# A change to a kernel

A Trainium2 kernel in raw Bass. Each change is traced through the code before it is run; then its result is given, and at the end why.

## The inputs

From the reference program:

~~~python
D_MODEL = 1024
BATCH = 1
SEQ = 1024
DEPTH = 2
DEC_BATCH = 1
DEC_SEQ = 512
PAST_LEN = 128
GRID_W = 64
Q_BLOCK = 128
EPS = 1e-6
ROPE_THETA = 10000.0
NEG_INF = -1e30
A_HEADS = 8
A_HEAD_DIM = 64
DILATED_CONFIGS = ((128, 1), (512, 4), (2048, 16))
MLA_HEADS = 8
MLA_Q_RANK = 256
MLA_KV_RANK = 128
MLA_NOPE_DIM = 64
MLA_ROPE_DIM = 32
MLA_V_DIM = 64
C_HEADS = 16
C_KV_HEADS = 4
C_HEAD_DIM = 64
A_WIDTH = A_HEADS * A_HEAD_DIM
B_WIDTH = MLA_HEADS * MLA_V_DIM
AB_WIDTH = A_WIDTH + B_WIDTH
SPLIT_AB = list(np.cumsum([A_WIDTH, A_WIDTH, A_WIDTH, MLA_Q_RANK, MLA_KV_RANK, MLA_ROPE_DIM]))
IN_AB = 3 * A_WIDTH + MLA_Q_RANK + MLA_KV_RANK + MLA_ROPE_DIM + AB_WIDTH
C_WIDTH = C_HEADS * C_HEAD_DIM
C_KV_WIDTH = C_KV_HEADS * C_HEAD_DIM
SPLIT_C = list(np.cumsum([C_WIDTH, C_KV_WIDTH, C_KV_WIDTH]))
IN_C = C_WIDTH + 2 * C_KV_WIDTH + C_WIDTH
N_EVEN_LAYERS = (DEPTH + 1) // 2
N_ODD_LAYERS = DEPTH // 2
kernel_name = "hybrid_dilated_mla_axial_gqa_encoder"
def setup_inputs(seed: int = 0) -> dict:
    key = jax.random.key(seed)
    ks = jax.random.split(key, 16)
    def w(k, shape, fan_in):
        return jax.random.normal(k, shape, jnp.float32) * (fan_in ** -0.5)
    def gain(k, shape):
        return 1.0 + 0.05 * jax.random.normal(k, shape, jnp.float32)
    return {
        "x_prompt": jax.random.normal(ks[0], (BATCH, SEQ, D_MODEL), jnp.float32),
        "x_sample": jax.random.normal(ks[1], (DEC_BATCH, DEC_SEQ, D_MODEL), jnp.float32),
        "norm_pre": gain(ks[2], (DEPTH, D_MODEL)),
        "norm_post": gain(ks[3], (DEPTH, D_MODEL)),
        "w_in_ab": w(ks[4], (N_EVEN_LAYERS, D_MODEL, IN_AB), D_MODEL),
        "mla_q_norm": gain(ks[5], (N_EVEN_LAYERS, MLA_Q_RANK)),
        "w_uq": w(ks[6], (N_EVEN_LAYERS, MLA_Q_RANK, MLA_HEADS * (MLA_NOPE_DIM + MLA_ROPE_DIM)), MLA_Q_RANK),
        "mla_kv_norm": gain(ks[7], (N_EVEN_LAYERS, MLA_KV_RANK)),
        "w_ukv": w(ks[8], (N_EVEN_LAYERS, MLA_KV_RANK, MLA_HEADS * (MLA_NOPE_DIM + MLA_V_DIM)), MLA_KV_RANK),
        "w_out_ab": w(ks[9], (N_EVEN_LAYERS, AB_WIDTH, D_MODEL), AB_WIDTH),
        "w_in_c": w(ks[10], (N_ODD_LAYERS, D_MODEL, IN_C), D_MODEL),
        "c_q_norm": gain(ks[11], (N_ODD_LAYERS, C_HEAD_DIM)),
        "c_k_norm": gain(ks[12], (N_ODD_LAYERS, C_HEAD_DIM)),
        "w_out_c": w(ks[13], (N_ODD_LAYERS, C_WIDTH, D_MODEL), C_WIDTH),
    }
def setup_inputs(seed=0):
    import zlib
    import numpy as np
    out = dict(_drawn_inputs(seed))
    spreads = {}
    factors = {'mla_q_norm': 3.33}
    for name, (base, spread) in spreads.items():
        noise = np.random.default_rng([zlib.crc32(name.encode()), seed]).standard_normal(out[name].shape)
        drawn = base * np.exp(spread * noise) if base else spread * noise
        out[name] = __import__('jax').numpy.asarray(drawn.astype(out[name].dtype))
    for name, factor in factors.items():
        out[name] = (out[name] * factor).astype(out[name].dtype)
    return out
~~~

## The kernel

This version passes the check below. Parts that the changes do not touch are left out, as marked.

~~~python
from contextlib import ExitStack
import concourse.bass as bass
from concourse import mybir
F32 = mybir.dt.float32
F32R = mybir.dt.float32r
ALU = mybir.AluOpType
ACT = mybir.ActivationFunctionType
AX_X = mybir.AxisListType.X
P = 128
D = 1024
KT = D // P
SEQ, DEC = 1024, 512
T = SEQ + DEC
CH = 512
NC = T // CH
TT = T // P
EPS = 1e-6
HD = 64
ROPE = 32
BW = 1920
AUG = 8
SWAP16 = [(i + 16) % 32 for i in range(32)]
def ds(start, size):
    return bass.ds(start, size)
def wait_count(eng, sem, value):
    if isinstance(value, int) and value <= 0:
        return
    eng.wait_ge(sem, value)
# ... lines 29 to 38 left out
class Arena:
    def __init__(self, nc):
        self.nc, self.sems = nc, []
    def sem(self, name):
        self.sems.append(self.nc.alloc_semaphore(name=name))
        return self.sems[-1]
# ... lines 45 to 48 left out
    def scope(self):
        return Scope(self.nc)
class Scope(ExitStack):
# ... lines 52 to 54 left out
    def sb(self, name, shape, dtype=F32):
        return self.enter_context(self.nc.sbuf_tensor(name, shape, dtype))
    def both(self, name, shape):
        offset = (self.nc.sbuf_base + 31) // 32 * 32
        plain = self.sb(name, shape)
        return plain, self.nc.alloc_sbuf_tensor_at(f"{name}_r", shape, F32R, offset=offset)
    def banks(self, name, count):
        return self.enter_context(self.nc.psum_tensor(name, [P, count * CH], F32))
def project(nc, ar, tag, x, rstd, tiles, gain, groups, values, consts, src=None, tabs=None):
    XH, XF, XL = x
    ones, epst, arrays = consts
    x_in = [ar.sem(f"{tag}_x_in{c}") for c in range(NC)]
    x_sq, x_sum, x_sd, x_rstd, x_h, x_hi = (ar.sem(f"{tag}_x_{n}") for n in ("sq", "sum", "sd", "rstd", "h", "hi"))
    x_lo_v, x_lo_p = ar.sem(f"{tag}_x_lo_v"), ar.sem(f"{tag}_x_lo_p")
    NT = sum(g[2] for g in groups)
    raw_in = [ar.sem(f"{tag}_w_in{i}") for i in range(2)]
    w_scaled, w_hi, w_ready = ar.sem(f"{tag}_w_scaled"), ar.sem(f"{tag}_w_hi"), ar.sem(f"{tag}_w_ready")
    acc_ready = ar.sem(f"{tag}_acc_ready")
    acc_read = {g[1]: ar.sem(f"{tag}_acc_read{g[1]}") for g in groups}
    acc_read[NT] = ar.sem(f"{tag}_acc_read_v")
    v_used = ar.sem(f"{tag}_v_used")
    hi_ready = ar.sem(f"{tag}_hi_ready")
    stored = [ar.sem(f"{tag}_stored{i}") for i in range(3)]
    g_exp, g_one, g_rcp = ar.sem(f"{tag}_g_exp"), ar.sem(f"{tag}_g_one"), ar.sem(f"{tag}_g_rcp")
    has_qk = any(g[0] == "qk" for g in groups)
    if has_qk:
        q_raw, q_sum, q_sd, q_rstd = (ar.sem(f"{tag}_q_{x}") for x in ("raw", "sum", "sd", "rstd"))
        q_sw, q_cos, q_sin, q_rot, q_done, q_lo, q_seen = (
            ar.sem(f"{tag}_q_{x}") for x in ("sw", "cos", "sin", "rot", "done", "lo", "seen"))
    hi0, qk0, nh, nq = {}, {}, 0, 0
    for kind, t0, nt, _ in groups:
        hi0[t0], qk0[t0] = nh, nq
# ... lines 87 to 92 stand in the diff
        wg = sc.sb(f"{tag}_wg", [P, D])
        wh = [sc.sb(f"{tag}_wh{i}", [P, D], F32R) for i in range(2)]
        wl = [sc.sb(f"{tag}_wl{i}", [P, D], F32R) for i in range(2)]
        sh, sl, ta, tb = ([sc.sb(f"{tag}_{n}{i}", [P, CH]) for i in range(3)] for n in ("sh", "sl", "ta", "tb"))
        if src is not None:
# ... lines 98 to 109 left out
        bank = [acc[:, i * CH:(i + 1) * CH] for i in range(6)]
        sums = [ssb[:, i * CH:(i + 1) * CH] for i in range(2)]
        block = sc.enter_context(nc.Block())
        def cols(c):
            return slice(c * CH, (c + 1) * CH)
# ... lines 115 to 121 left out
        def _(sp):
# ... lines 123 to 137 left out
            for kind, t0, nt, opt in groups:
                final = t0 + nt == NT
                def pair(i, first, last):
                    for b in range(2):
                        tl = i * 2 + b
# ... lines 143 to 149 stand in the diff
                            else:
                                sp.wait_ge(acc_read[t0], tl * 3 + (c + 1))
# ... lines 152 to 158 stand in the diff
            nhd = values["heads"]
            def store_half(half):
                for i in range(6 * half, 6 * half + 6):
                    sp.wait_ge(acc_read[NT], i + 1)
                    for part, stage in (("hi", sh), ("lo", sl)):
                        sp.dma_start(values[part].rearrange("h p i d -> p h i d")[:, :, i, :],
                                     stage[i % 3][:, 0:nhd * HD].rearrange("p (h d) -> p h d", d=HD)
                                     ).then_inc(stored[i % 3], 16)
            for u in range(VU):
                b = (NT + u) % 2
                sp.wait_ge(w_ready, NT + u - 1)
                sp.dma_start(raw[b][:, 0:W], values["w"][u % (VU // 2)]).then_inc(raw_in[b], 16)
                if u == VU // 2 + 1:
# ... lines 172 to 178 stand in the diff
                def v(x):
                    return x[:, 0:w].rearrange("p (k n) -> p k n", k=g.shape[1])
                gb = g.unsqueeze(2).to_broadcast([P, g.shape[1], w // g.shape[1]])
                pool.wait_ge(raw_in[b], counts[1])
                wait_count(pool, free_sem, counts[0])
                nc.gpsimd.tensor_tensor(v(wh[b]), v(raw[b]), gb, ALU.mult).then_inc(w_hi, 1)
                wait_count(pool, w_ready, t)
                nc.gpsimd.tensor_tensor(v(wg), v(raw[b]), gb, ALU.mult).then_inc(w_scaled, 1)
# ... lines 187 to 191 left out
            lo = x_split(pool, x_lo_p, nc.gpsimd, 1)
# ... lines 193 to 197 left out
            for kind, t0, nt, opt in groups:
                final = t0 + nt == NT
                def pair(i, first, last):
                    for b in range(2):
                        tl = i * 2 + b
# ... lines 203 to 205 left out
                        for c in range(NC if kind == "qk" else 0):
                            m = tl * 3 + (qk0[t0] + c)
                            pc = slice((c * CH) % SEQ, (c * CH) % SEQ + CH)
                            pool.wait_ge(q_sw, m + 1)
                            nc.gpsimd.tensor_tensor(ta[c][:], ta[c][:], tabs[opt["cos"]][1][:, pc], ALU.mult
                                                    ).then_inc(q_cos, 1)
                            nc.gpsimd.tensor_tensor(tb[c][:], tb[c][:], tabs[opt["sin"]][1][:, pc], ALU.mult
                                                    ).then_inc(q_sin, 1)
                steps(pool, nt // 2, pair)
            for u in range(VU):
                W = values["w"].shape[2]
# ... lines 217 to 225 left out
        def _(pe):
# ... lines 227 to 275 left out
            W = values["w"].shape[2] // 2
# ... lines 277 to 295 left out
        def _(act):
# ... lines 297 to 318 left out
            for kind, t0, nt, opt in groups:
                scale = opt.get("scale", 1.0)
                if kind == "gate" and nq:
                    act.wait_ge(q_lo, nq)
                def sd(m, slot):
# ... lines 324 to 327 left out
                def hi(m, c, uses, nhi):
                    act.wait_ge(q_done, m + 1)
                    wait_count(act, stored[c], uses)
                    nc.scalar.activation(sh[c][:].bitcast(F32R), ta[c][:], ACT.Copy).then_inc(hi_ready, 1)
                def pair(i, first, last):
                    for b in range(2):
                        tl = i * 2 + b
                        t = tl + t0
                        for c in range(NC):
# ... lines 337 to 347 stand in the diff
                                wait_count(act, g_rcp, tl * 3 + (c - 2))
                                nc.scalar.activation(ta[c][:], products, ACT.Exp, scale=-1.0).then_inc(g_exp, 1)
                            elif kind == "qk":
                                wait_count(act, q_lo, m - 2)
                                nc.scalar.activation(ta[c][:], products, ACT.Copy).then_inc(q_raw, 1)
# ... lines 353 to 360 left out
                    if kind == "qk" and last:
                        mm = qk0[t0] + 3 * nt
                        sd(mm - 1, 1)
                        hi(mm - 2, 1, (t0 + nt - 1) * 32, mm - 2)
                        hi(mm - 1, 2, (t0 + nt - 1) * 32, mm - 1)
                steps(act, nt // 2, pair)
# ... lines 367 to 373 stand in the diff
        def _(dve):
            lo_tile = x_split(dve, x_lo_v, nc.vector, 0)
            for c in range(NC):
                if src is not None:
                    dve.wait_ge(x_in[c], 16)
                    dve.wait_ge(x_sd, c + 1)
                    nc.vector.reciprocal(rstd[:, cols(c)], rstd[:, cols(c)]).then_inc(x_rstd, 1)
# ... lines 381 to 391 left out
            for kind, t0, nt, opt in groups:
                scale = opt.get("scale", 1.0)
# ... lines 394 to 402 left out
                def lo(m, c):
                    dve.wait_ge(hi_ready, hi0[t0] - qk0[t0] + m + 1)
                    dve.wait_ge(q_done, m + 1)
                    nc.vector.tensor_tensor(sl[c][:].bitcast(F32R), ta[c][:], sh[c][:], ALU.subtract
                                            ).then_inc(q_lo, 1)
                def pair(i, first, last):
                    for b in range(2):
                        tl = i * 2 + b
                        t = tl + t0
                        for c in range(NC):
                            products = bank[3 * b + c]
                            m = tl * 3 + (qk0[t0] + c)
                            if kind == "split":
                                dve.wait_ge(hi_ready, tl * 3 + (hi0[t0] + c + 1))
                                nc.vector.scalar_tensor_tensor(out=sl[c][:].bitcast(F32R), in0=products, scalar=scale,
                                                               in1=sh[c][:], op0=ALU.mult, op1=ALU.subtract
                                                               ).then_inc(acc_read[t0], 1)
                            elif kind == "gate":
                                g = tl * 3 + (c + 1)
                                dve.wait_ge(g_exp, g)
                                nc.vector.tensor_scalar(ta[c][:], ta[c][:], 1.0, None, ALU.add).then_inc(g_one, 1)
# ... lines 424 to 430 stand in the diff
                                wait_apart(dve, q_raw, m + 1, q_seen)
                                nc.vector.stream_shuffle(tb[c][:], ta[c][:], SWAP16).then_inc(q_sw, 1)
                                if not (first and lag < 2):
                                    lo(m - 2, (c - 2) % 3)
                                if not (first and lag < 1):
                                    norm_rope(m - 1, (c - 1) % 3, (lag - 1) % 2)
                    if kind == "qk" and last:
                        mm = qk0[t0] + 3 * nt
# ... lines 439 to 441 left out
                if kind in ("split", "gate", "qk"):
                    steps(dve, nt // 2, pair)
            for i in range(TT):
                W = values["w"].shape[2] // 2
# ... lines 446 to 481 stand in the diff
        sums = [ssb[:, i * CH:(i + 1) * CH] for i in range(2)]
# ... lines 483 to 658 stand in the diff
    NP, NS = SEQ // P, DEC // P
    LAG = 3
    NU = 2 * NP + NS
    MAXES = {3: (0, 1), 4: (2, 3), 5: (4, 5, 6), 6: (7, 8, 9), 7: (10, 11, 12), 8: (13, 14, 15),
# ... lines 663 to 683 left out
    with ar.scope() as sc:
        KS = P if stacked else KQ
        Q1 = [sc.sb(f"{tag}_Q1{i}", [P, T], F32R) for i in range(2)]
        K2 = [sc.sb(f"{tag}_K2{i}", [P, T], F32R) for i in range(2)]
        Q3 = [sc.sb(f"{tag}_Q3{i}", [P, T], F32R) for i in range(2)]
# ... lines 689 to 695 left out
        MH = sc.sb(f"{tag}_MH", [P, NP, 2])
        M = sc.sb(f"{tag}_M", [P, 2 * AUG])
# ... lines 698 to 708 left out
        SM = sc.banks(f"{tag}_SM", 2)
        OP = sc.banks(f"{tag}_OP", 2)
# ... lines 711 to 982 left out
def output_projection(nc, ar, l, S, A, Y, rstd_next, gpost, ones, epst, xin, xout):
# ... lines 984 to 986 left out
    NB = 5
# ... lines 988 to 991 left out
    w_hi, w_lo = ar.sem(f"{tag}_w_hi"), ar.sem(f"{tag}_w_lo")
# ... lines 993 to 999 left out
    sum_ready, sd_ready = ar.sem(f"{tag}_sum_ready"), ar.sem(f"{tag}_sd_ready")
    rstd_ready, next_ready = ar.sem(f"{tag}_rstd_ready"), ar.sem(f"{tag}_next_ready")
# ... lines 1002 to 1006 left out
    with ar.scope() as sc:
        WH = sc.sb(f"{tag}_WH", [P, KT, D], F32R)
        WF, WL = sc.both(f"{tag}_WL", [P, KT, D])
        XH = [sc.sb(f"{tag}_XH{i}", [P, KT, CH], F32R) for i in range(2)]
        EF, ER = sc.both(f"{tag}_extra", [P, KT, CH])
        G = [sc.sb(f"{tag}_G{i}", [P, CH]) for i in range(2)]
        R = [sc.sb(f"{tag}_res{i}", [P, CH]) for i in range(2)]
        sq = [sc.sb(f"{tag}_sq{i}", [P, CH]) for i in range(2)]
# ... lines 1015 to 1023 left out
        sums = sc.banks(f"{tag}_sums", 1)
        block = sc.enter_context(nc.Block())
        def cols(c):
            return slice(c * CH, (c + 1) * CH)
# ... lines 1028 to 1189 left out
        def _(dve):
# ... lines 1191 to 1199 left out
            for period, t, g, a, p, x in stages():
# ... lines 1201 to 1229 left out
                if a is not None and t > 0:
                    dve.wait_ge(y_sq, a * KT + t + 1)
                    wait_count(dve, y_added, a * (KT - 1) + t - 1)
                    nc.vector.tensor_tensor(sq_sum[:], sq_sum[:], sq[t % 2][:], ALU.add).then_inc(y_added, 1)
def build_trunk(nc, A):
    ar = Arena(nc)
    def scratch(name, shape):
        return nc.dram_tensor(name, shape, F32, kind="Internal").ap()
    S = {"O": scratch("att_out", [32 * HD, T]),
         "Z": scratch("att_den", [32, T]),
# ... lines 1240 to 1250 stand in the diff
        ones = sc.sb("ones", [P, P])
        epst = sc.sb("epst", [P, 1])
        gpre = [sc.sb(f"gpre{l}", [P, KT]) for l in range(2)]
        gpost = [sc.sb(f"gpost{l}", [P, KT]) for l in range(2)]
# ... lines 1255 to 1268 stand in the diff
            return S[name, part][ds(h, 1), :, :, :].rearrange("a p i d -> (a p) i d")
        def load_v(name, h, B):
            return [(B["VH"][:, :, 0:HD], values_of(name, "hi", h)), (B["VL"][:, :, 0:HD], values_of(name, "lo", h))]
        attention(nc, ar, "a", A, 8, 2,
                  lambda h, i, j, B: [(B["Q1"][0:HD, :], per_head("qA", "hi", h, HD)),
                                      (B["Q1"][HD:P, :], per_head("qA", "hi", h, HD)),
                                      (B["K2"][0:HD, :], per_head("kA", "hi", h, HD)),
                                      (B["K2"][HD:P, :], per_head("kA", "lo", h, HD))],
                  lambda h, i, j, B: [(B["Q3"][0:HD, :], per_head("qA", "lo", h, HD)),
# ... lines 1278 to 1290 stand in the diff
            rstd = s1.sb("rstd1", [P, T])
            output_projection(nc, ar, 0, S, A, Y, rstd, gpost[0], ones, epst, A["xT"], S["X1"])
            project(nc, ar, "p1", (s1.sb("XH1", [P, KT, T], F32R), *Y), rstd, A["w_tiles1"], gpre[1],
                    [("qk", 0, 8, {"hi": S["qC", "hi"], "lo": S["qC", "lo"], "cos": "cos_q", "sin": "sin_q"}),
# ... lines 1295 to 1347 left out
def kernel(x_prompt, x_sample, norm_pre, norm_post, w_in_ab, mla_q_norm, w_uq, mla_kv_norm, w_ukv,
# ... lines 1349 to 1353 left out
        return w.reshape(KT, P, -1, P).transpose(2, 1, 0, 3).reshape(-1, P, D)
    def value_units(w):
        return w.reshape(KT // 2, 2, P, -1).transpose(0, 2, 1, 3).reshape(KT // 2, P, -1)
    def columns(g):
# ... lines 1358 to 1365 stand in the diff
    arrays = {
        "xT": np.concatenate([np.asarray(x_prompt)[0].T, np.asarray(x_sample)[0].T], axis=1),
# ... lines 1368 to 1374 stand in the diff
        "g_lat": np.concatenate([columns(np.asarray(mla_q_norm)[0]), columns(np.asarray(mla_kv_norm)[0])], axis=1),
        "g_heads": np.stack([np.concatenate([g, g]) for g in (gq, gq[swap], gk, gk[swap])], axis=1),
    }
    arrays.update(shape_constants())
    arrays = {k: np.ascontiguousarray(v) for k, v in arrays.items()}
    nc = bacc.Bacc("TRN2", target_bir_lowering=False, num_devices=1)
    A = {k: nc.dram_tensor(f"in_{k}", v.shape, mybir.dt.from_np(v.dtype), kind="ExternalInput").ap()
         for k, v in arrays.items()}
    A["yT"] = nc.dram_tensor("yT", (D, T), F32, kind="ExternalOutput").ap()
# ... lines 1384 to 1387 left out
~~~

## The check

Each version is built for the chip and then run in the instruction-level simulator with its race detector on. The run must end, and the outputs must be finite and agree with the reference within bounds. A version can fail by a data race, a semaphore race, a deadlock, NaN or inf, wrong values, a read of memory that it has not written, or a refusal by the build. The simulator fills memory that was never written with NaN and refuses most reads of bytes that still belong to an earlier tile.

## Change 1, to the kernel above

~~~diff
--- before.py
+++ after.py
@@ -87,6 +87,7 @@
         nh += 3 * nt if kind in ("split", "qk") else 0
         nq += 3 * nt if kind == "qk" else 0
     vhi0 = nh
+    K = sum(g[2] for g in groups if g[0] == "keep")
     VU = KT
     with ar.scope() as sc:
         raw = [sc.sb(f"{tag}_raw{i}", [P, D]) for i in range(2)]
@@ -143,7 +144,7 @@
                         t = tl + t0
                         if not (final and last):
                             load(t + 2, b)
-                        for c in range(NC):
+                        for c in range(NC if kind != "keep" else 0):
                             rows = ds(tl * P, P)
                             if kind == "qk":
                                 sp.wait_ge(q_lo, tl * 3 + (qk0[t0] + c + 1))
@@ -152,7 +153,7 @@
                             if kind in ("split", "qk"):
                                 sp.dma_start(opt["hi"][rows, cols(c)], sh[c][:]).then_inc(stored[c], 16)
                                 sp.dma_start(opt["lo"][rows, cols(c)], sl[c][:]).then_inc(stored[c], 16)
-                            elif kind in ("raw", "gate"):
+                            else:
                                 sp.dma_start(opt["out"][rows, cols(c)], sh[c][:]).then_inc(stored[c], 32)
                 steps(sp, nt // 2, pair)
             W = values["w"].shape[2]
@@ -172,7 +173,7 @@
                     store_half(0)
             store_half(1)
             for c in range(3):
-                sp.wait_ge(stored[c], 32 * (NT + TT // 3))
+                sp.wait_ge(stored[c], 32 * (NT - K + TT // 3))
         @block.gpsimd
         def _(pool):
             def split(t, b, w, g, counts, free_sem=acc_ready):
@@ -337,11 +338,11 @@
                             products = bank[3 * b + c]
                             act.wait_ge(acc_ready, t * 3 + (c + 1))
                             m = tl * 3 + (qk0[t0] + c)
-                            if kind == "raw":
-                                wait_count(act, stored[c], t * 32)
-                                nc.scalar.activation(sh[c][:], products, ACT.Copy).then_inc(acc_read[t0], 1)
+                            if kind == "keep":
+                                nc.scalar.activation(opt["out"][:, ds(tl, 1), cols(c)].rearrange("p a n -> p (a n)"),
+                                                     products, ACT.Copy).then_inc(acc_read[t0], 1)
                             elif kind == "split":
-                                wait_count(act, stored[c], t * 32)
+                                wait_count(act, stored[c], (t - K) * 32)
                                 nc.scalar.activation(sh[c][:].bitcast(F32R), products, ACT.Copy, scale=scale
                                                      ).then_inc(hi_ready, 1)
                             elif kind == "gate":
@@ -367,7 +368,7 @@
             for i in range(TT):
                 W = values["w"].shape[2] // 2
                 act.wait_ge(acc_ready, 3 * NT + i + 1)
-                act.wait_ge(stored[i % 3], 32 * (NT + i // 3))
+                act.wait_ge(stored[i % 3], 32 * (NT - K + i // 3))
                 nc.scalar.activation(sh[i % 3][:, 0:W].bitcast(F32R), bank[i % 6][:, 0:W], ACT.Copy
                                      ).then_inc(hi_ready, 1)
         @block.vector
@@ -424,7 +425,7 @@
                                 dve.wait_ge(g_one, g)
                                 nc.vector.reciprocal(tb[c][:], ta[c][:]).then_inc(g_rcp, 1)
                                 dve.wait_ge(g_rcp, g)
-                                wait_count(dve, stored[c], t * 32)
+                                wait_count(dve, stored[c], (t - K) * 32)
                                 nc.vector.tensor_tensor(sh[c][:], products, tb[c][:], ALU.mult).then_inc(acc_read[t0], 1)
                             elif kind == "qk":
                                 lag = 3 * b + c
@@ -446,36 +447,43 @@
                 dve.wait_ge(hi_ready, vhi0 + i + 1)
                 nc.vector.tensor_tensor(sl[i % 3][:, 0:W].bitcast(F32R), bank[i % 6][:, 0:W],
                                         sh[i % 3][:, 0:W], ALU.subtract).then_inc(acc_read[NT], 1)
-def latent_projections(nc, ar, S, A, ones, epst):
+def latent_projections(nc, ar, S, A, latent, ones, epst):
     scale = float(HD + ROPE) ** -0.5
-    W3 = [("q", h, c) for h in range(8) for c in range(NC)] + [("k", j, c) for j in range(4) for c in range(NC)] \
-        + [("v", i, 0) for i in range(TT)]
-    units = [("r", 0, c) for c in range(NC)] + W3
-    lat_in = [ar.sem(f"l_in{c}") for c in range(NC)]
+    chunk_units = [[("r", 0, c), ("R", 0, c), ("R", 1, c)] + [("q", j, c) for j in range(4)]
+                   + [("k", j, c) for j in range(4)] + [("v", 4 * c + j, c) for j in range(4)] for c in range(NC)]
+    units = sum(chunk_units, [])
+    n_units = len(units)
+    products = [u for u in range(n_units) if units[u][0] != "r"]
+    ropes = [u for u in range(n_units) if units[u][0] in "rR"]
+    finish_order = []
+    for u in range(n_units + 2):
+        if u < n_units and u not in ropes:
+            finish_order.append(u)
+        if u - 2 in ropes:
+            finish_order.append(u - 2)
+    place = {u: i for i, u in enumerate(finish_order)}
+    NST = 4
     w_in, tab_in = ar.sem("l_w_in"), ar.sem("l_tab_in")
     sq_ready, sum_ready, sd_ready, rstd_ready = (ar.sem(f"l_{x}") for x in ("sq", "sum", "sd", "rstd"))
     n_ready, n_hi, n_lo = ar.sem("l_n"), ar.sem("l_n_hi"), ar.sem("l_n_lo")
-    w_mul, w_hi, w_lo = ar.sem("l_w_mul"), ar.sem("l_w_hi"), ar.sem("l_w_lo")
+    w_mul, w_lo = ar.sem("l_w_mul"), ar.sem("l_w_lo")
     mm_done, u_raw, u_sw, u_cos, u_sin, u_rot, u_hi, u_lo = (
         ar.sem(f"l_u_{x}") for x in ("mm", "raw", "sw", "cos", "sin", "rot", "hi", "lo"))
-    stored = [ar.sem(f"l_stored{i}") for i in range(3)]
-    roped = {u: sum(x[0] in "qr" for x in units[:u]) for u in range(len(units) + 1)}
+    stored = [ar.sem(f"l_stored{i}") for i in range(NST)]
+    LF, LR = latent
     with ar.scope() as sc:
-        L = sc.sb("l_L", [P, 4, T])
-        CH_ = sc.sb("l_ch", [P, 3, T], F32R)
-        CL_ = sc.sb("l_cl", [P, 3, T], F32R)
+        LH = sc.sb("l_high", [P, 3, T], F32R)
         wr = sc.sb("l_wr", [P, 2560])
         wh = sc.sb("l_wh", [P, 2560], F32R)
         wl = sc.sb("l_wl", [P, 2560], F32R)
         g = sc.sb("l_g", [P, 3])
         cos, sin = sc.sb("l_cos", [P, SEQ]), sc.sb("l_sin", [P, SEQ])
         sq = [sc.sb(f"l_sq{i}", [P, CH]) for i in range(2)]
-        sd = sc.sb("l_sd", [P, 2, CH])
-        nt_ = [sc.sb(f"l_nt{i}", [P, CH]) for i in range(2)]
+        sd = [sc.sb(f"l_sd{i}", [P, 2, CH]) for i in range(2)]
         ta = [sc.sb(f"l_ta{i}", [P, CH]) for i in range(3)]
         tb = [sc.sb(f"l_tb{i}", [P, CH]) for i in range(3)]
-        sh = [sc.sb(f"l_sh{i}", [P, CH]) for i in range(3)]
-        sl = [sc.sb(f"l_sl{i}", [P, CH]) for i in range(3)]
+        sh = [sc.sb(f"l_sh{i}", [P, CH]) for i in range(NST)]
+        sl = [sc.sb(f"l_sl{i}", [P, CH]) for i in range(NST)]
         acc = sc.banks("l_acc", 6)
         ssb = sc.banks("l_ssb", 2)
         bank = [acc[:, i * CH:(i + 1) * CH] for i in range(6)]
@@ -483,176 +491,225 @@
         block = sc.enter_context(nc.Block())
         def cols(c):
             return slice(c * CH, (c + 1) * CH)
-        def rows(kind):
-            return {"q": slice(0, 96), "k": slice(0, P), "v": slice(0, P), "r": slice(64, 96)}[kind]
+        def rows(u):
+            return slice(0, ROPE if units[u][0] == "r" else P)
+        def bank_of(u):
+            return bank[products.index(u) % 6]
+        parts = ((0, 2), (2, 1))
         @block.sync
         def _(sp):
-            for c in range(NC):
-                sp.dma_start(L[:, :, cols(c)], S["latent"].rearrange("(k p) t -> p k t", p=P)[:, :, cols(c)]
-                             ).then_inc(lat_in[c], 16)
             sp.dma_start(wr[:, 0:1536].rearrange("p (k n) -> p k n", k=2),
                          A["w_uq"].rearrange("(k p) n -> p k n", p=P)).then_inc(w_in, 16)
             sp.dma_start(wr[:, 1536:2560], A["w_ukv"]).then_inc(w_in, 16)
             sp.dma_start(g[:], A["g_lat"]).then_inc(w_in, 16)
             sp.dma_start(cos[:], A["cosB"]).then_inc(tab_in, 16)
             sp.dma_start(sin[:], A["sinB"]).then_inc(tab_in, 16)
-            for u, (kind, j, c) in enumerate(units):
-                sp.wait_ge(u_lo, u + 1)
-                s = u % 3
+            for i, u in enumerate(finish_order):
+                kind, j, c = units[u]
+                sp.wait_ge(u_lo, i + 1)
+                s = i % NST
                 for part, st in (("hi", sh), ("lo", sl)):
-                    if kind == "q":
-                        dst, src = S["qB", part][j * 96:(j + 1) * 96, cols(c)], st[s][0:96, :]
-                    elif kind == "k":
-                        dst, src = S["kB", part][j * P:(j + 1) * P, cols(c)], st[s][:]
-                    elif kind == "r":
-                        dst, src = S["krB", part][:, cols(c)], st[s][64:96, :]
+                    src = st[s][rows(u), :]
+                    if kind == "v":
+                        dst = S["vB", part].rearrange("h p i d -> p h i d")[:, :, j, :]
+                        src = src.rearrange("p (h d) -> p h d", d=HD)
                     else:
-                        dst = S["vB", part].rearrange("h p i d -> p h i d")[:, :, j, :]
-                        src = st[s][:].rearrange("p (h d) -> p h d", d=HD)
+                        n = ROPE if kind == "r" else P
+                        name = {"q": "qB", "R": "qrB", "k": "kB", "r": "krB"}[kind]
+                        dst = S[name, part][j * n:(j + 1) * n, cols(c)]
                     sp.dma_start(dst, src).then_inc(stored[s], 16)
-            for s in range(3):
-                sp.wait_ge(stored[s], 32 * len(range(s, len(units), 3)))
-        parts = ((0, 2), (2, 1))
+            for s in range(NST):
+                sp.wait_ge(stored[s], 32 * len(range(s, n_units, NST)))
         @block.gpsimd
         def _(pool):
+            def weights(c0, c1, gb, shape, done):
+                def v(x):
+                    return x[:, c0:c1].rearrange("p (k n) -> p k n", k=shape)
+                for i, out in enumerate((wh, wr)):
+                    nc.gpsimd.tensor_tensor(v(out), v(wr), gb, ALU.mult).then_inc(w_mul, 1)
+                pool.wait_ge(w_mul, 2 * done)
+                nc.gpsimd.tensor_tensor(wl[:, c0:c1], wr[:, c0:c1], wh[:, c0:c1].bitcast(F32), ALU.subtract
+                                        ).then_inc(w_lo, 1)
+            def low_parts(c):
+                for k in range(3):
+                    pool.wait_ge(n_hi, 3 * c + k + 1)
+                    nc.gpsimd.tensor_tensor(LR[:, k, cols(c)], LF[:, k, cols(c)], LH[:, k, cols(c)].bitcast(F32),
+                                            ALU.subtract).then_inc(n_lo, 1)
+                pool.wait_ge(n_lo, 3 * c + 3)
+            def rope(c):
+                for u in ropes:
+                    if units[u][2] != c:
+                        continue
+                    i, r = ropes.index(u), rows(u)
+                    s, pc = i % 3, slice((c * CH) % SEQ, (c * CH) % SEQ + CH)
+                    pool.wait_ge(u_sw, i + 1)
+                    wait_count(pool, u_sin, i)
+                    nc.gpsimd.tensor_tensor(ta[s][r, :], ta[s][r, :], cos[r, pc], ALU.mult).then_inc(u_cos, 1)
+                    nc.gpsimd.tensor_tensor(tb[s][r, :], tb[s][r, :], sin[r, pc], ALU.mult).then_inc(u_sin, 1)
+                pool.wait_ge(u_sin, 3 * c + 3)
             pool.wait_ge(w_in, 48)
-            gb = g[:, 0:2].unsqueeze(2).to_broadcast([P, 2, 768])
-            for out in (wh, wr):
-                nc.gpsimd.tensor_tensor(out[:, 0:1536].rearrange("p (k n) -> p k n", k=2),
-                                        wr[:, 0:1536].rearrange("p (k n) -> p k n", k=2), gb, ALU.mult
-                                        ).then_inc(w_mul, 1)
-                nc.gpsimd.tensor_tensor(out[:, 1536:2560], wr[:, 1536:2560], g[:, 2:3].to_broadcast([P, 1024]),
-                                        ALU.mult).then_inc(w_mul, 1)
-            pool.wait_ge(w_mul, 4)
-            nc.gpsimd.tensor_tensor(wl[:], wr[:], wh[:].bitcast(F32), ALU.subtract).then_inc(w_lo, 1)
-            pool.wait_ge(w_lo, 1)
+            weights(0, 1536, g[:, 0:2].unsqueeze(2).to_broadcast([P, 2, 768]), 2, 1)
+            low_parts(0)
+            weights(1536, 2560, g[:, 2:3].unsqueeze(2).to_broadcast([P, 1, 1024]), 1, 2)
+            pool.wait_ge(w_lo, 2)
+            low_parts(1)
             pool.wait_ge(tab_in, 32)
-            for u, (kind, j, c) in enumerate(units):
-                if kind in "qr":
-                    s, k = u % 3, roped[u]
-                    pc = slice((c * CH) % SEQ, (c * CH) % SEQ + CH)
-                    pool.wait_ge(u_sw, k + 1)
-                    nc.gpsimd.tensor_tensor(ta[s][64:96, :], ta[s][64:96, :], cos[64:96, pc], ALU.mult
-                                            ).then_inc(u_cos, 1)
-                    nc.gpsimd.tensor_tensor(tb[s][64:96, :], tb[s][64:96, :], sin[64:96, pc], ALU.mult
-                                            ).then_inc(u_sin, 1)
+            rope(0)
+            low_parts(2)
+            rope(1)
+            rope(2)
         @block.tensor
         def _(pe):
-            n = 0
-            for c in range(NC):
+            def statistics(c):
+                n = 3 * c
                 for q, (k0, nk) in enumerate(parts):
-                    x = 2 * c + q
-                    wait_count(pe, sd_ready, x - 1)
+                    wait_count(pe, sd_ready, 2 * c + q - 1)
                     for k in range(nk):
                         pe.wait_ge(sq_ready, n + 1)
                         nc.tensor.matmul(sums[q], ones[:], sq[n % 2][:], start=(k == 0), stop=(k == nk - 1)
                                          ).then_inc(sum_ready, 1)
                         n += 1
-            pe.wait_ge(w_lo, 1)
-            pe.wait_ge(n_lo, 9)
-            for w, (kind, j, c) in enumerate(W3):
-                u = w + 3
-                wait_count(pe, u_raw, u - 5)
-                b = bank[w % 6]
-                if kind == "q":
+            def unit(u):
+                kind, j, c = units[u]
+                w = products.index(u)
+                if w >= 6:
+                    before = products[w - 6]
+                    if before in ropes:
+                        pe.wait_ge(u_raw, ropes.index(before) + 1)
+                    else:
+                        pe.wait_ge(u_lo, place[before] + 1)
+                out = bank_of(u)
+                if kind in "qR":
                     for k in range(2):
-                        ws = slice(k * 768 + j * 96, k * 768 + (j + 1) * 96)
-                        for i, (a, x) in enumerate(((wh, CH_), (wh, CL_), (wl, CH_))):
-                            mm = nc.tensor.matmul(b[0:96, :], a[:, ws], x[:, k, cols(c)],
+                        o = k * 768 + (512 if kind == "R" else 0) + j * P
+                        for i, (a, x) in enumerate(((wh, LH), (wh, LR), (wl, LH))):
+                            mm = nc.tensor.matmul(out, a[:, o:o + P], x[:, k, cols(c)],
                                                   start=(k == 0 and i == 0), stop=(k == 1 and i == 2))
                 elif kind == "k":
                     ws = slice(1536 + j * P, 1536 + (j + 1) * P)
-                    for i, (a, x) in enumerate(((wh, CH_), (wh, CL_), (wl, CH_))):
-                        mm = nc.tensor.matmul(b, a[:, ws], x[:, 2, cols(c)], start=(i == 0), stop=(i == 2))
+                    for i, (a, x) in enumerate(((wh, LH), (wh, LR), (wl, LH))):
+                        mm = nc.tensor.matmul(out, a[:, ws], x[:, 2, cols(c)], start=(i == 0), stop=(i == 2))
                 else:
                     tok = slice(j * P, (j + 1) * P)
-                    for i, (x, a) in enumerate(((CH_, wh), (CL_, wh), (CH_, wl))):
-                        mm = nc.tensor.matmul(b, x[:, 2, tok], a[:, 2048:2560], start=(i == 0), stop=(i == 2))
+                    for i, (x, a) in enumerate(((LH, wh), (LR, wh), (LH, wl))):
+                        mm = nc.tensor.matmul(out, x[:, 2, tok], a[:, 2048:2560], start=(i == 0), stop=(i == 2))
                 mm.then_inc(mm_done, 1)
+            def chunk(c):
+                if c == 0:
+                    pe.wait_ge(w_lo, 1)
+                pe.wait_ge(n_lo, 3 * c + 3)
+                for u in range(n_units):
+                    if units[u][2] == c and units[u][0] != "r":
+                        if units[u] == ("k", 0, 0):
+                            pe.wait_ge(w_lo, 2)
+                        unit(u)
+            statistics(0)
+            statistics(1)
+            chunk(0)
+            statistics(2)
+            chunk(1)
+            chunk(2)
         @block.scalar
         def _(act):
-            n = m = 0
-            for c in range(NC):
-                act.wait_ge(lat_in[c], 16)
-                for q, (k0, nk) in enumerate(parts):
-                    for k in range(k0, k0 + nk):
-                        wait_count(act, sum_ready, n - 1)
-                        nc.scalar.activation(sq[n % 2][:], L[:, k, cols(c)], ACT.Square).then_inc(sq_ready, 1)
-                        n += 1
+            def statistics(c):
+                for k in range(3):
+                    n = 3 * c + k
+                    wait_count(act, sum_ready, n - 1)
+                    nc.scalar.activation(sq[n % 2][:], LF[:, k, cols(c)], ACT.Square).then_inc(sq_ready, 1)
                 for q, (k0, nk) in enumerate(parts):
                     act.wait_ge(sum_ready, 3 * c + k0 + nk)
-                    wait_count(act, n_ready, 3 * c)
-                    nc.scalar.activation(sd[:, q, :], sums[q], ACT.Sqrt, bias=epst[:], scale=1.0 / (nk * P)
+                    wait_count(act, n_ready, 3 * (c - 1))
+                    nc.scalar.activation(sd[c % 2][:, q, :], sums[q], ACT.Sqrt, bias=epst[:], scale=1.0 / (nk * P)
                                          ).then_inc(sd_ready, 1)
+            def high_parts(c):
                 for k in range(3):
-                    act.wait_ge(n_ready, m + 1)
-                    nc.scalar.activation(CH_[:, k, cols(c)], nt_[m % 2][:], ACT.Copy).then_inc(n_hi, 1)
-                    m += 1
-            def hi(u):
-                kind, s = units[u][0], u % 3
-                if kind in "qr":
-                    act.wait_ge(u_rot, roped[u] + 1)
-                wait_count(act, stored[s], 32 * (u // 3))
-                act.wait_ge(u_raw, u + 1)
-                nc.scalar.activation(sh[s][rows(kind), :].bitcast(F32R), ta[s][rows(kind), :], ACT.Copy
-                                     ).then_inc(u_hi, 1)
-            for u, (kind, j, c) in enumerate(units):
-                s = u % 3
-                wait_count(act, u_lo, u - 2)
-                if kind == "r":
-                    nc.scalar.activation(ta[s][64:96, :], L[64:96, 3, cols(c)], ACT.Copy).then_inc(u_raw, 1)
+                    act.wait_ge(n_ready, 3 * c + k + 1)
+                    nc.scalar.activation(LH[:, k, cols(c)], LF[:, k, cols(c)], ACT.Copy).then_inc(n_hi, 1)
+            def finish(u):
+                i = place[u]
+                wait_count(act, stored[i % NST], 32 * (i // NST))
+                if u in ropes:
+                    act.wait_ge(u_rot, ropes.index(u) + 1)
+                    src = ta[ropes.index(u) % 3][rows(u), :]
                 else:
-                    act.wait_ge(mm_done, u - 2)
-                    nc.scalar.activation(ta[s][rows(kind), :], bank[(u - 3) % 6][rows(kind), :], ACT.Copy,
-                                         scale=scale if kind == "q" else 1.0).then_inc(u_raw, 1)
-                if u >= 2:
-                    hi(u - 2)
-            hi(len(units) - 2)
-            hi(len(units) - 1)
+                    act.wait_ge(mm_done, products.index(u) + 1)
+                    src = bank_of(u)
+                nc.scalar.activation(sh[i % NST][rows(u), :].bitcast(F32R), src, ACT.Copy,
+                                     scale=scale if units[u][0] == "q" else 1.0).then_inc(u_hi, 1)
+            def chunk(c):
+                for u in range(n_units):
+                    if units[u][2] == c:
+                        if u in ropes:
+                            i = ropes.index(u)
+                            if i >= 3:
+                                act.wait_ge(u_lo, place[ropes[i - 3]] + 1)
+                            if units[u][0] == "r":
+                                nc.scalar.activation(ta[i % 3][0:ROPE, :], LF[0:ROPE, 3, cols(c)], ACT.Copy
+                                                     ).then_inc(u_raw, 1)
+                            else:
+                                act.wait_ge(mm_done, products.index(u) + 1)
+                                nc.scalar.activation(ta[i % 3][:], bank_of(u), ACT.Copy, scale=scale
+                                                     ).then_inc(u_raw, 1)
+                        else:
+                            finish(u)
+                        if u - 2 in ropes:
+                            finish(u - 2)
+            statistics(0)
+            statistics(1)
+            high_parts(0)
+            high_parts(1)
+            chunk(0)
+            statistics(2)
+            high_parts(2)
+            chunk(1)
+            chunk(2)
         @block.vector
         def _(dve):
-            m = 0
-            for c in range(NC):
-                dve.wait_ge(lat_in[c], 16)
+            def normalise(c):
                 dve.wait_ge(sd_ready, 2 * c + 2)
-                nc.vector.reciprocal(sd[:, 0, :], sd[:, 0, :]).then_inc(rstd_ready, 1)
-                nc.vector.reciprocal(sd[:, 1, :], sd[:, 1, :]).then_inc(rstd_ready, 1)
+                s = sd[c % 2]
+                nc.vector.reciprocal(s[:, 0, :], s[:, 0, :]).then_inc(rstd_ready, 1)
+                nc.vector.reciprocal(s[:, 1, :], s[:, 1, :]).then_inc(rstd_ready, 1)
                 dve.wait_ge(rstd_ready, 2 * c + 2)
                 for k in range(3):
-                    wait_count(dve, n_lo, m - 1)
-                    nc.vector.tensor_tensor(nt_[m % 2][:], L[:, k, cols(c)], sd[:, k // 2, :], ALU.mult
+                    nc.vector.tensor_tensor(LF[:, k, cols(c)], LF[:, k, cols(c)], s[:, k // 2, :], ALU.mult
                                             ).then_inc(n_ready, 1)
-                    dve.wait_ge(n_hi, m + 1)
-                    dve.wait_ge(n_ready, m + 1)
-                    nc.vector.tensor_tensor(CL_[:, k, cols(c)], nt_[m % 2][:], CH_[:, k, cols(c)].bitcast(F32),
-                                            ALU.subtract).then_inc(n_lo, 1)
-                    m += 1
-            def rot(u):
-                kind, s = units[u][0], u % 3
-                if kind in "qr":
-                    dve.wait_ge(u_cos, roped[u] + 1)
-                    dve.wait_ge(u_sin, roped[u] + 1)
-                    nc.vector.tensor_tensor(ta[s][64:96, :], ta[s][64:96, :], tb[s][64:96, :], ALU.add
-                                            ).then_inc(u_rot, 1)
-            def lo(u):
-                kind, s = units[u][0], u % 3
-                dve.wait_ge(u_hi, u + 1)
-                if kind in "qr":
-                    dve.wait_ge(u_rot, roped[u] + 1)
-                r = rows(kind)
-                nc.vector.tensor_tensor(sl[s][r, :].bitcast(F32R), ta[s][r, :], sh[s][r, :], ALU.subtract
-                                        ).then_inc(u_lo, 1)
-            for u, (kind, j, c) in enumerate(units):
-                if kind in "qr":
-                    dve.wait_ge(u_raw, u + 1)
-                    nc.vector.stream_shuffle(tb[u % 3][64:96, :], ta[u % 3][64:96, :], SWAP16).then_inc(u_sw, 1)
-                if u >= 1:
-                    rot(u - 1)
-                if u >= 2:
-                    lo(u - 2)
-            rot(len(units) - 1)
-            lo(len(units) - 2)
-            lo(len(units) - 1)
+            def rotate(u):
+                i = ropes.index(u)
+                r, s = rows(u), i % 3
+                dve.wait_ge(u_cos, i + 1)
+                dve.wait_ge(u_sin, i + 1)
+                nc.vector.tensor_tensor(ta[s][r, :], ta[s][r, :], tb[s][r, :], ALU.add).then_inc(u_rot, 1)
+            def finish(u):
+                i, r = place[u], rows(u)
+                dve.wait_ge(u_hi, i + 1)
+                out, hi = sl[i % NST][r, :].bitcast(F32R), sh[i % NST][r, :]
+                if u in ropes:
+                    dve.wait_ge(u_rot, ropes.index(u) + 1)
+                    nc.vector.tensor_tensor(out, ta[ropes.index(u) % 3][r, :], hi, ALU.subtract).then_inc(u_lo, 1)
+                else:
+                    nc.vector.scalar_tensor_tensor(out=out, in0=bank_of(u), in1=hi, op0=ALU.mult, op1=ALU.subtract,
+                                                   scalar=scale if units[u][0] == "q" else 1.0).then_inc(u_lo, 1)
+            def chunk(c):
+                for u in range(n_units):
+                    if units[u][2] == c:
+                        if u in ropes:
+                            i = ropes.index(u)
+                            r = rows(u)
+                            dve.wait_ge(u_raw, i + 1)
+                            nc.vector.stream_shuffle(tb[i % 3][r, :], ta[i % 3][r, :], SWAP16).then_inc(u_sw, 1)
+                        if u - 1 in ropes:
+                            rotate(u - 1)
+                        if u not in ropes:
+                            finish(u)
+                        if u - 2 in ropes:
+                            finish(u - 2)
+            normalise(0)
+            normalise(1)
+            chunk(0)
+            normalise(2)
+            chunk(1)
+            chunk(2)
 def attention(nc, ar, tag, A, heads, unroll, load_a, load_b, n_a, n_b, KQ, o_head0, S, biased=False):
     stacked = KQ == HD
     KA = KQ + AUG
@@ -1240,11 +1297,10 @@
          ("RZ", "hi"): scratch("att_rden_hi", [32, T]),
          ("RZ", "lo"): scratch("att_rden_lo", [32, T]),
          "X1": scratch("x_mid", [D, T]),
-         "latent": scratch("latent", [4 * P, T]),
          "gate0": scratch("silu_gate0", [D, T]), "gate1": scratch("silu_gate1", [D, T])}
     for part in ("hi", "lo"):
         for name, shape in (("qA", [512, T]), ("kA", [512, T]), ("vA", [8, P, TT, HD]),
-                            ("qB", [8 * 96, T]), ("kB", [512, T]), ("krB", [ROPE, T]), ("vB", [8, P, TT, HD]),
+                            ("qB", [512, T]), ("qrB", [256, T]), ("kB", [512, T]), ("krB", [ROPE, T]), ("vB", [8, P, TT, HD]),
                             ("qC", [1024, T]), ("kC", [256, T]), ("vC", [4, P, TT, HD])):
             S[name, part] = scratch(f"{name}_{part}", shape)
     with ar.scope() as sc:
@@ -1255,14 +1311,17 @@
         set_up(nc, ar, ones, epst, gpre, gpost, A)
         consts = (ones, epst, A)
         with ar.scope() as s1:
-            XH = s1.sb("XH0", [P, KT, T], F32R)
-            project(nc, ar, "p0", (XH, *s1.both("XL0", [P, KT, T])), s1.sb("rstd0", [P, T]), A["w_tiles0"], gpre[0],
-                    [("split", 0, 4, {"hi": S["qA", "hi"], "lo": S["qA", "lo"], "scale": HD ** -0.5}),
-                     ("split", 4, 4, {"hi": S["kA", "hi"], "lo": S["kA", "lo"]}),
-                     ("raw", 8, 4, {"out": S["latent"]}),
-                     ("gate", 12, 8, {"out": S["gate0"]})],
-                    {"w": A["wv0"], "heads": 8, "hi": S["vA", "hi"], "lo": S["vA", "lo"]}, consts, src=A["xT"])
-        latent_projections(nc, ar, S, A, ones, epst)
+            latent = s1.both("latent", [P, 4, T])
+            with ar.scope() as s2:
+                XH = s2.sb("XH0", [P, KT, T], F32R)
+                project(nc, ar, "p0", (XH, *s2.both("XL0", [P, KT, T])), s2.sb("rstd0", [P, T]), A["w_tiles0"],
+                        gpre[0],
+                        [("keep", 0, 4, {"out": latent[0]}),
+                         ("split", 4, 4, {"hi": S["qA", "hi"], "lo": S["qA", "lo"], "scale": HD ** -0.5}),
+                         ("split", 8, 4, {"hi": S["kA", "hi"], "lo": S["kA", "lo"]}),
+                         ("gate", 12, 8, {"out": S["gate0"]})],
+                        {"w": A["wv0"], "heads": 8, "hi": S["vA", "hi"], "lo": S["vA", "lo"]}, consts, src=A["xT"])
+            latent_projections(nc, ar, S, A, latent, ones, epst)
         def per_head(name, part, h, n):
             return S[name, part][ds(h * n, n), :]
         def values_of(name, part, h):
@@ -1278,13 +1337,15 @@
                                       (B["K3"][0:HD, :], per_head("kA", "hi", h, HD))] + load_v("vA", h, B),
                   4, 4, HD, 0, S, biased=True)
         attention(nc, ar, "b", A, 8, 2,
-                  lambda h, i, j, B: [(B["Q1"][0:96, :], per_head("qB", "hi", h, 96)),
+                  lambda h, i, j, B: [(B["Q1"][0:HD, :], per_head("qB", "hi", h, HD)),
+                                      (B["Q1"][HD:96, :], per_head("qrB", "hi", h, ROPE)),
                                       (B["K3"][0:HD, :], per_head("kB", "hi", h, HD)),
                                       (B["K3"][HD:96, :], S["krB", "hi"])],
                   lambda h, i, j, B: [(B["K2"][0:HD, :], per_head("kB", "lo", h, HD)),
                                       (B["K2"][HD:96, :], S["krB", "lo"]),
-                                      (B["Q3"][0:96, :], per_head("qB", "lo", h, 96))] + load_v("vB", h, B),
-                  3, 5, 96, 8, S)
+                                      (B["Q3"][0:HD, :], per_head("qB", "lo", h, HD)),
+                                      (B["Q3"][HD:96, :], per_head("qrB", "lo", h, ROPE))] + load_v("vB", h, B),
+                  4, 6, 96, 8, S)
         ar.recycle()
         with ar.scope() as s1:
             Y = s1.both("Y0", [P, KT, T])
@@ -1358,8 +1419,9 @@
         return g.reshape(-1, P).T
     w0, w1 = np.asarray(w_in_ab)[0], np.asarray(w_in_c)[0]
     kr = w0[:, 1920:1952]
-    cols0 = np.concatenate([w0[:, 0:1024], w0[:, 1536:1920], kr, kr, kr, kr, w0[:, 1952:2976]], axis=1)
+    cols0 = np.concatenate([w0[:, 1536:1920], kr, kr, kr, kr, w0[:, 0:1024], w0[:, 1952:2976]], axis=1)
     cols1 = np.concatenate([w1[:, 0:1280], w1[:, 1536:2560]], axis=1)
+    wq = np.asarray(w_uq)[0].reshape(2 * P, 8, HD + ROPE)
     wk = np.asarray(w_ukv)[0].reshape(P, 8, 2, HD)
     gq, gk = np.asarray(c_q_norm)[0], np.asarray(c_k_norm)[0]
     swap = np.arange(HD) // 32 * 32 + (np.arange(HD) + 16) % 32
@@ -1368,7 +1430,7 @@
         "w_tiles0": feature_tiles(cols0), "wv0": value_units(w0[:, 1024:1536]),
         "w_tiles1": feature_tiles(cols1), "wv1": value_units(w1[:, 1280:1536]),
         "w_out0": feature_tiles(np.asarray(w_out_ab)[0]), "w_out1": feature_tiles(np.asarray(w_out_c)[0]),
-        "w_uq": np.asarray(w_uq)[0],
+        "w_uq": np.concatenate([wq[:, :, 0:HD].reshape(2 * P, 512), wq[:, :, HD:].reshape(2 * P, 256)], axis=1),
         "w_ukv": np.concatenate([wk[:, :, 0].reshape(P, 512), wk[:, :, 1].reshape(P, 512)], axis=1),
         "gpre": np.stack([columns(g) for g in np.asarray(norm_pre)]),
         "gpost": np.stack([columns(g) for g in np.asarray(norm_post)]),
~~~

### Trace

1. The diff in order.
 - `project`: new `K` (tiles of kind "keep"). SP skips stores for "keep". The `stored` thresholds become `(t - K) * 32`, `32 * (NT - K + i // 3)` and `32 * (NT - K + TT // 3)`. ACT copies "keep" products into SBUF.
 - `latent_projections`: setup and bodies rewritten for all five engines. It takes `latent = (LF, LR)`, has 45 units, four staging slots and new semaphore thresholds.
 - `build_trunk`: DRAM "latent" removed, `qB` narrowed to 512 rows, `qrB` added, new scope nesting and group order.
 - Attention "b": loads split, counts 4 and 6.
 - Host: `cols0` and `w_uq` columns permuted.

2. Does the `stored` count still match in `project`? NT = 20, K = 4. Tiles 0 to 3 add nothing. Tile 4 (first split) waits for (4-4)*32 = 0; tile 5 waits for 32, after tile 4's two 16s. Tile 12 (first gate) waits for 256 = 8 tiles * 32. The value phase starts at 32*16 = 512, and the end asks 32*(16+4) = 640. Layer 1's printed group is "qk"; with no "keep" there, K = 0. The counts agree.

3. Other counters: "keep" adds nothing to `nh`, exactly as "raw" did. So `hi0[4]` = 0, `hi0[8]` = 12 and `vhi0` = 24. `acc_read` is keyed by `g[1]`: 0, 4, 8, 12. The new copy increments `acc_read[t0]` three times a tile, as the "raw" copy did. PE's bank waits are left out, and they see the same count per group.

4. Is the "keep" destination legal? `opt["out"][:, ds(tl, 1), cols(c)]` is [128, 1, 512], flattened to [128, 512], in SBUF, within [P, 4, T] for tl 0 to 3. ACT reads PSUM and writes SBUF, which it may do. Each (tl, c) is written once, so no slot wait is needed.

5. Host columns: `cols0` now gives 256 q latent + 128 kv + 4*32 kr = tiles 0 to 3, then qA tiles 4 to 7, kA 8 to 11 and gate 12 to 19. That matches the groups. Feature tile 3 holds kr in rows 0 to 31, which `LF[0:ROPE, 3, ...]` reads.

6. Who writes `LF` before ACT squares it? ACT in the `project` block, all 12 copies. PE and others finish that block before the next; memory is already handed from scope to scope across blocks there. DVE's first `LF` access also follows `sd_ready`, a chain starting from ACT itself.

7. Statistics. `sq[n % 2]` waits `sum_ready` >= n-1, so matmul n-2 is done. PE waits `sd_ready` >= 2c+q-1: for c = 2, q = 0 that is 3, the Sqrt of (1, 0). `sd[c % 2]` for c = 2 waits `n_ready` >= 3, after chunk 0's three products. In-place `LF` writes follow `sd_ready`, which follows all squares of that chunk. `LR` shares bytes with `LF`: Pool waits `n_hi` 3c+k+1, and ACT's copy waited `n_ready`, so the write and the other read precede it. `LF` tile 3 is never overwritten.

8. Weights. `weights(0, 1536, ...)` makes `wh`, then scales `wr` in place, waits `w_mul` >= 2 and writes `wl`, with `w_lo` = 1. The second call waits for 4 and gives `w_lo` = 2. PE's q and R slices end at 768+512+256 = 1536, behind `w_lo` >= 1; ("k", 0, 0) waits for 2, and the v units follow. The Trainium skill page on GPSIMD warns about Pool reading partitions another core wrote; here each core rereads its own, and the subtraction has its wait.

9. Orders of finishing. Units 0, 1, 2 are r, R, R. `finish_order` runs 0, 3, 1, 4, 2, 5, ... ACT: at u=2 finish(0), at u=3 finish(3) then finish(1), at u=4 finish(4) then finish(2). DVE has the same sequence. Chunks have 15 units, so unit 15 looks back at 13 and 14, which are v. The last two are v also. `u_hi` and `u_lo` rise in `place` order.

10. Slots. Finish i waits `stored[i % 4]` >= 32*(i//4); i = 4 needs 32, both stores of i = 0. `sl` is protected through `u_hi`. At the end, slot 0 has 12 uses and needs 384; the other slots have 11. `ta[i % 3]` for i = 3 waits `u_lo` >= place[0]+1, after DVE's read. `tb` follows the same chain through `u_raw`.

11. PSUM. Could PE rewrite a bank still being read? w = 6 follows products[0], which is R: `u_raw` >= 2, since ropes.index(1) = 1; that is ACT's copy of it. w = 8 follows unit 3: `u_lo` >= 2, the DVE subtract, which itself came after ACT's hi. So ACT and DVE never share a bank at once. Banks are 6 + 2 = 8.

12. Cycles? ACT goes stats 0, stats 1, high 0, high 1, chunk 0, stats 2, high 2, chunks 1, 2. Pool's low(1) needs `n_hi` = 6, before ACT chunk 0. `rope(0)` needs DVE chunk 0, which needs ACT copies and mm 1, 2, available after low(0). Pool's low(2) needs high 2, which needs PE's statistics(2) after chunk 0, whose bank waits chunk 0 on ACT and DVE meet. In chunk 0, DVE at u=1 shuffles 1 and rotates 0, so ACT's finish(0) finds `u_rot` = 1. PE chunk 1 and `rope(1)` follow. No cycle appears.

13. Values. q is scaled both in hi and in `in0 * scale - hi`. R is scaled at the raw copy and then finished with 1.0. Tile j of q holds heads 2j and 2j+1 at 64 rows; R holds four heads at 32 rows each, and the shuffle permutes each 32 block. The permuted `w_uq` agrees: 512 nope columns, then 256 rope.

14. Rope tables: `cos[r, pc]` used rows 64 to 96 and now uses 0 to 32 and 0 to 128. The DMA fills all of [P, SEQ], so the bytes are written. Whether every 32-row block of `cosB` and `sinB` repeats is in left-out lines; nothing printed contradicts it.

15. Space in `project`: latent 24576, XH and XL 98304, rstd 6144, weights 28672, staging 24576, in all 182272 bytes. The Trainium skill's SBUF page gives about 208 KiB usable; the unseen `src` buffers would have to exceed some 30000 bytes.

16. Attention "b": load_a lists 4 DMAs; load_b lists 4 + 2 = 6. The counts 4 and 6 match, and rows 0:64 and 64:96 together cover the old 0:96.

17. No fault follows from the printed lines. The riskiest new access is the in-place `LR` write over `LF`, closed by `pool.wait_ge(n_hi, 3 * c + k + 1)`. The table rows of step 14 leave some doubt about values. The forecast is a pass.

Verdict before the run: it passes the check (chance of passing: 83 in 100).

### Result

The version passed the check.

## Why change 1 passed

A near version deadlocked:

~~~text
DeadlockException: Deadlock detected!
simulate(): machine quiescent with 41 timeline(s) still parked — deadlock:
  core 0 I-3018: parked on SemWait { wait: SyncWait { sync_type: semaphore, id: 150, ant_name: Some("l_u_lo"), wait_mode: sem_ge_imm, wait_value: Some(1), wait_reg: None }, receive_overhead_ns: 0 }
  core 0 I-3191: parked on SemWait { wait: SyncWait { sync_type: semaphore, id: 145, ant_name: Some("l_u_sw"), wait_mode: sem_ge_imm, wait_value: Some(3), wait_reg: None }, receive_overhead_ns: 8 }
[cut]
~~~

From that version to this one (the hunks that bear on the fault; 5 others are left out):

~~~diff
--- before.py
+++ after.py
@@ -481,6 +481,6 @@
         sq = [sc.sb(f"l_sq{i}", [P, CH]) for i in range(2)]
         sd = [sc.sb(f"l_sd{i}", [P, 2, CH]) for i in range(2)]
-        ta = [sc.sb(f"l_ta{i}", [P, CH]) for i in range(2)]
-        tb = [sc.sb(f"l_tb{i}", [P, CH]) for i in range(2)]
+        ta = [sc.sb(f"l_ta{i}", [P, CH]) for i in range(3)]
+        tb = [sc.sb(f"l_tb{i}", [P, CH]) for i in range(3)]
         sh = [sc.sb(f"l_sh{i}", [P, CH]) for i in range(NST)]
         sl = [sc.sb(f"l_sl{i}", [P, CH]) for i in range(NST)]
@@ -642,12 +642,12 @@
                         if u in ropes:
                             i = ropes.index(u)
-                            if i >= 2:
-                                act.wait_ge(u_lo, place[ropes[i - 2]] + 1)
+                            if i >= 3:
+                                act.wait_ge(u_lo, place[ropes[i - 3]] + 1)
                             if units[u][0] == "r":
-                                nc.scalar.activation(ta[i % 2][0:ROPE, :], LF[0:ROPE, 3, cols(c)], ACT.Copy
+                                nc.scalar.activation(ta[i % 3][0:ROPE, :], LF[0:ROPE, 3, cols(c)], ACT.Copy
                                                      ).then_inc(u_raw, 1)
                             else:
                                 act.wait_ge(mm_done, products.index(u) + 1)
-                                nc.scalar.activation(ta[i % 2][:], bank_of(u), ACT.Copy, scale=scale
+                                nc.scalar.activation(ta[i % 3][:], bank_of(u), ACT.Copy, scale=scale
                                                      ).then_inc(u_raw, 1)
                         else:
~~~

The place most easily broken is reuse of the rope buffer `ta` on ACT, whose `chunk` waits for an old unit before it finishes units that DVE still needs.

`finish_order` starts 0, 3, 1, 4, 2, so `place[0]` is 0. In the passing version the first such wait falls at `i` = 3, which is unit 15: `act.wait_ge(u_lo, place[ropes[i - 3]] + 1)` asks for 1. By then ACT has issued `finish(0)`, at u = 2, so DVE can reach its subtract. Units 16 and 17 ask for 3 and 5, also from chunk 0.

With two buffers the same line read `ropes[i - 2]` under `if i >= 2`. At unit 2 ACT then waited for `u_lo` >= 1 ahead of the copy and ahead of its own `finish(u - 2)`, which is `finish(0)`. DVE's `u_lo` increment for unit 0 needs `u_hi` >= 1 from that call, and sits behind a shuffle that needs `u_raw` >= 3 from the blocked copy.

The message fits: the wait on `l_u_sw` for 3 is Pool in `rope(0)`, the only place that waits on that semaphore. The wait on `l_u_lo` for 1 has two candidates, ACT at unit 2 and SP at its first `sp.wait_ge(u_lo, i + 1)`. I-3018 is numbered below Pool's I-3191, and the code writes the sync block before Pool's and the scalar block after it, so the line shown is probably SP's, starved by the same missing increment. ACT's own wait would then be among the lines that are cut. The rule comes from the code: a wait must not depend on a later instruction of the same in-order queue. The near version on a chip is not run.

The trace in hindsight. Steps 9 and 10 supplied the deciding facts: at u = 2 ACT runs `finish(0)`, and the `ta` wait begins at i = 3. Step 10 used that wait only to protect the buffer, and step 12, which looked for cycles, did not set it against the position of `finish(0)` on ACT. That is the one cycle the near version shows, so the pass rested on a correct but incomplete search.

Step 3 leaned on PE bank waits that are left out, step 6 on the hand-over between blocks, step 14 on unseen table rows and step 15 on unseen `src` buffers. The pass settles these for the check: the table values agree and the space suffices.

To carry over. When a software pipeline finishes a unit two steps late and also waits for a buffer to come free, check that each engine issues the finishing call for the old unit before the wait that depends on it; here a lag of two needed three buffers.
